# A change to a kernel

A Trainium2 kernel in Tile. Each change is traced through the code before it is run; then its result is given, and at the end why.

## The inputs

From the reference program:

~~~python
D_MODEL = 1024
BATCH = 1
SEQ = 512
DEPTH = 1
PLE_DIM = 256
BRANCH_WIDTH = 512
N_BRANCH = 3
SSM_WIDTH = BRANCH_WIDTH
SSM_GROUP = 16
SSM_GROUPS = SSM_WIDTH // SSM_GROUP
SSM_STATE = 64
DT_MIN = 1e-3
DT_MAX = 1e-1
CONV_WIDTH = BRANCH_WIDTH
CONV_TAPS = 3
HEAD_DIM = 64
N_Q_HEADS = BRANCH_WIDTH // HEAD_DIM
N_KV_HEADS = 2
GQA_GROUP = N_Q_HEADS // N_KV_HEADS
ATTN_WIDTH = N_Q_HEADS * HEAD_DIM
KV_WIDTH = N_KV_HEADS * HEAD_DIM
WINDOW = 128
BLOCK = WINDOW
ATTN_SCALE = 1.0 / math.sqrt(HEAD_DIM)
REL_BUCKETS = 32
REL_MAX_DIST = 128
FFN_HIDDEN = -(-8 * D_MODEL // (3 * 256)) * 256
RMS_EPS = 1e-6
IN_SIZES = (SSM_WIDTH, CONV_WIDTH, CONV_WIDTH, CONV_WIDTH, ATTN_WIDTH, KV_WIDTH, KV_WIDTH, N_BRANCH * D_MODEL)
IN_WIDTH = SSM_WIDTH + 3 * CONV_WIDTH + ATTN_WIDTH + 2 * KV_WIDTH + N_BRANCH * D_MODEL
kernel_name = "hybrid_s5_shortconv_swa_gated_trunk"
~~~

The reference program's inputs, by name, type and shape:

~~~text
x: float32 [1, 512, 1024]
p: float32 [1, 1, 512, 256]
rel_bias: float32 [32, 8]
norm_mix: float32 [1, 1024]
w_in: float32 [1, 1024, 5888]
ssm_lambda_re: float32 [1, 32, 64]
ssm_lambda_im: float32 [1, 32, 64]
ssm_b_re: float32 [1, 32, 64, 16]
ssm_b_im: float32 [1, 32, 64, 16]
ssm_c_re: float32 [1, 32, 16, 64]
ssm_c_im: float32 [1, 32, 16, 64]
ssm_d: float32 [1, 512]
ssm_log_dt: float32 [1, 32]
ssm_w_glu: float32 [1, 512, 512]
conv_w: float32 [1, 3, 512]
attn_sinks: float32 [1, 8]
w_branch: float32 [1, 3, 512, 1024]
w_out: float32 [1, 1024, 1024]
norm_ffn: float32 [1, 1024]
w_ffn_in: float32 [1, 1024, 5632]
w_ffn_out: float32 [1, 2816, 1024]
norm_ple: float32 [1, 1024]
w_ple_gate: float32 [1, 1024, 1024]
w_ple_proj: float32 [1, 256, 1024]
norm_final: float32 [1024]
~~~

## The kernel

This version passes the check below. Parts that the changes do not touch are left out, as marked.

~~~python
import math
from collections import deque
from contextlib import ExitStack
import concourse.bass as bass
import concourse.tile as tile
from concourse import mybir
from concourse._compat import with_exitstack
F32 = mybir.dt.float32
F32R = mybir.dt.float32r
I32 = mybir.dt.int32
AF = mybir.ActivationFunctionType
ALU = mybir.AluOpType
PSUM = bass.MemoryType.PSUM
DRAM = bass.MemoryType.DRAM
T = 512
D = 1024
KD = D // 128
FFN = 2816
EPS = 1e-6
NEG = -1.0e30
MAGIC = 12582912.0
TWO_PI_DN = 6.28318500518798828125
# ... lines 23 to 26 left out
C_ID = 0
C_OH = 128
C_CI = 512
C_CM = 576
C_KI = 640
C_SG = 649
C_SP = 650
C_HP = 651
C_NH = 652
C_N = 656
def _const_table():
# ... lines 38 to 49 left out
        else:
            c[32, C_OH + e] = NEG
    c[:, C_CI:C_CI + 64] = np.arange(64, dtype=np.float32)
    c[:, C_CM:C_CM + 64] = 1.0
    c[:, C_CM] = 0.0
    c[:, C_KI:C_KI + 9] = 8.0 - np.arange(9, dtype=np.float32)
    c[:64, C_SG] = -1.0
    c[64:, C_SG] = 1.0
    c[:, C_SP] = c[:, C_SG] * np.float32(TWO_PI_DN)
    c[:, C_HP] = np.float32(math.pi / 2)
    c[:, C_NH] = -0.5
    return c
@with_exitstack
def hybrid_trunk_kernel(
    ctx: ExitStack,
    tc: tile.TileContext,
    x, p, rel_bias, norm_mix, w_in, lam_re, lam_im, b_re, b_im, c_re, c_im, ssm_d, log_dt,
    w_glu, conv_w, sinks, w_branch, w_out, norm_ffn, w_ffn_in, w_ffn_out, norm_ple,
    w_ple_gate, w_ple_proj, norm_final, cst_in, out,
):
    nc = tc.nc
    pe, act, dve, pool, sp = nc.tensor, nc.scalar, nc.vector, nc.gpsimd, nc.sync
    x2 = x[0]
    out2 = out[0]
    ctx.enter_context(tc.manual_schedule(engines={mybir.EngineType.PE}))
    def open_pool(stack, name, bufs=1, **kw):
        return stack.enter_context(tc.tile_pool(name=name, bufs=bufs, **kw))
    const = open_pool(ctx, "const")
    gainp = open_pool(ctx, "gain")
    rawp = open_pool(ctx, "raw", 2)
    hla = open_pool(ctx, "hla", 4)
    hpool = open_pool(ctx, "hT")
    sm = open_pool(ctx, "sm", 4)
    dram = open_pool(ctx, "dram", space=DRAM)
    psz = open_pool(ctx, "psz", 5, space=PSUM)
    pst = open_pool(ctx, "pst", 3, space=PSUM)
    def ps_z():
        return psz.tile([128, 512], F32, tag="z", name="z")
    def ps_t():
        return pst.tile([128, 512], F32, tag="t", name="t")
    cst = const.tile([128, C_N], F32, tag="cst", name="cst")
    ident = cst[:, C_ID:C_ID + 128]
    def ccol(i, n=1):
        return cst[:, i:i + n]
    halves = []
    slabs = []
    def add_slab(ap, k, n, axis):
        s = len(slabs)
        slabs.append(dict(ap=ap, k=k, n=n, raw=None))
        cnt = 2 if k * n == 2048 else 1
        for i in range(cnt):
            halves.append(dict(s=s, i=i, cnt=cnt, axis=axis, hl=None))
    def kn(ap):
        return ap.rearrange("(k p) n -> p k n", p=128)
    W_IN = w_in[0]
    add_slab(kn(w_ple_proj[0]), 2, 1024, "n")
    Z_ORDER = [0, 2, 20, 16, 18, 8, 12, 4, 10, 14, 6]
    for c in Z_ORDER:
        add_slab(kn(W_IN[:, c * 128:c * 128 + 256]), 8, 256, "n")
    def add_gate(r, pair):
        c0 = 2816 + r * 1024 + pair * 256
        add_slab(kn(W_IN[:, c0:c0 + 256]), 8, 256, "n")
    def add_branch(r, pair):
        add_slab(kn(w_branch[0, r][:, pair * 256:pair * 256 + 256]), 4, 256, "n")
# ... lines 114 to 118 left out
    add_slab(kn(w_glu[0]), 4, 512, "n")
    add_gate(0, 1)
    add_branch(0, 0)
    add_branch(0, 1)
    for pair in (2, 3):
        add_gate(0, pair)
        add_branch(0, pair)
    for n in range(2):
        for kk in range(2):
            add_slab(kn(w_out[0][kk * 512:kk * 512 + 512, n * 512:n * 512 + 512]), 4, 512, "k")
    CHUNKS = [(0, 8), (8, 8), (16, 6)]
    for h0, hn in CHUNKS:
        for j in range(h0, h0 + hn, 2):
            for ab in range(2):
                c0 = ab * FFN + j * 128
                add_slab(kn(w_ffn_in[0][:, c0:c0 + 256]), 8, 256, "n")
        for n in range(2):
            for k0 in range(0, hn, 4):
                kq = min(4, hn - k0)
                r0 = (h0 + k0) * 128
                add_slab(kn(w_ffn_out[0][r0:r0 + kq * 128, n * 512:n * 512 + 512]), kq, 512, "k")
    for n in range(2):
        for kk in range(2):
            add_slab(kn(w_ple_gate[0][kk * 512:kk * 512 + 512, n * 512:n * 512 + 512]), 4, 512, "k")
    state = dict(split=0, load=0, next=0, slot=0, pools=[hla] * 4)
    def emit_load():
        s = slabs[state["load"]]
        state["load"] += 1
        t = rawp.tile([128, 2048], F32, tag="raw", name="raw")
        v = t[:, 0:s["k"] * s["n"]].rearrange("p (k n) -> p k n", k=s["k"])
        sp.dma_start(out=v, in_=s["ap"])
        s["raw"] = v
    def emit_split():
        h = halves[state["split"]]
        state["split"] += 1
        while state["load"] <= h["s"]:
            emit_load()
        s = slabs[h["s"]]
        k, n, i = s["k"], s["n"], h["i"]
        if h["cnt"] == 1:
            src = s["raw"]
        elif h["axis"] == "n":
            n //= 2
            src = s["raw"][:, :, i * n:(i + 1) * n]
        else:
            k //= 2
            src = s["raw"][:, i * k:(i + 1) * k, :]
        pl = state["pools"][state["slot"] % len(state["pools"])]
        state["slot"] += 1
        hi = pl.tile([128, 1024], F32R, tag="hi", name="hi").rearrange("p (k n) -> p k n", k=k)
        lo = pl.tile([128, 1024], F32R, tag="lo", name="lo").rearrange("p (k n) -> p k n", k=k)
        act.copy(out=hi, in_=src)
        dve.tensor_tensor(lo, src, hi.bitcast(F32), ALU.subtract)
        h["hl"] = (hi, lo)
        nxt = h["s"] + 2
        while state["load"] < min(nxt, len(slabs)):
            emit_load()
    def ensure(h):
        while state["split"] <= min(h, len(halves) - 1):
            emit_split()
    LOOK = [3]
    def take():
        h = state["next"]
        state["next"] += 1
        ensure(h + LOOK[0])
        return halves[h]["hl"]
    def split_ap(src, hi, lo):
        act.copy(out=hi, in_=src)
        dve.tensor_tensor(lo, src, hi.bitcast(F32), ALU.subtract)
    def mm3(ps, wh, wl, ah, al, first, last):
        pe.matmul(ps, wh, ah, start=first, stop=False)
        pe.matmul(ps, wh, al, start=False, stop=False)
        pe.matmul(ps, wl, ah, start=False, stop=last)
    peq = deque()
    def pump():
        if peq:
            peq.popleft()()
        if len(peq) > 6:
            peq.popleft()()
    def flush():
        while peq:
            peq.popleft()()
    def gemm_T(ps, hl, m0, ah, al, kn_, t0=0, t1=T):
        hi, lo = hl
        for k in range(kn_):
            mm3(ps[:, t0:t1], hi[:, k, m0:m0 + 128], lo[:, k, m0:m0 + 128],
                ah[:, k, t0:t1], al[:, k, t0:t1], k == 0, k == kn_ - 1)
            pump()
    bg = []
    def step():
        flush()
        for g in list(bg):
            try:
                next(g)
            except StopIteration:
                bg.remove(g)
    def drain():
        while bg or peq:
            step()
    def rstd_of(xt, junk):
        ss = sm.tile([128, 1], F32, tag="ss", name="ss")
        act.activation(out=junk, in_=xt, func=AF.Square, accum_out=ss)
        ms = sm.tile([128, 1], F32, tag="ms", name="ms")
        dve.tensor_scalar(ms, ss, 1.0 / D, EPS, ALU.mult, ALU.add)
        rs = sm.tile([128, 1], F32, tag="rs", name="rs")
        pool.tensor_tensor(rs, ms, ccol(C_NH), ALU.pow)
        return rs
    def norm_pre(np_, xt, gain):
        xn = np_.tile([128, D], F32, tag="xn", name="xn")
        rs = rstd_of(xt, xn)
        dve.scalar_tensor_tensor(xn, xt, rs, gain, ALU.mult, ALU.mult)
        return xn
    def norm_post(xn, dh, dl, t):
        for b in range(2):
            pt = ps_t()
            for k in range(4):
                pe.transpose(pt[:, k * 128:(k + 1) * 128], xn[:, (4 * b + k) * 128:(4 * b + k + 1) * 128], ident)
            v = pt.rearrange("p (k t) -> p k t", k=4)
            split_ap(v, dh[:, 4 * b:4 * b + 4, t * 128:(t + 1) * 128], dl[:, 4 * b:4 * b + 4, t * 128:(t + 1) * 128])
    def load_gain(v):
        g = gainp.tile([128, D], F32, tag="g", name="g")
        sp.dma_start(out=g, in_=v.partition_broadcast(128))
        return g
    def h_tiles():
        a = hpool.tile([128, KD, T], F32R, tag="h", name="h")
        b = hpool.tile([128, KD, T], F32R, tag="l", name="l")
        return a, b
    pp_d = dram.tile([T, D], F32, tag="pp", name="pp")
    su_d = dram.tile([512, 512], F32, tag="su", name="su")
    sy_d = dram.tile([512, 512], F32, tag="sy", name="sy")
    tb_d = dram.tile([128, 4 * 1536], F32, tag="tb", name="tb")
    bi_d = dram.tile([8, 384], F32, tag="bi", name="bi")
    pre = const.tile([128, 32, 9], F32, tag="pre", name="pre")
    pim = const.tile([128, 32, 9], F32, tag="pim", name="pim")
    mag8 = const.tile([128, 32], F32, tag="mag8", name="mag8")
    sink_b = const.tile([128, 8], F32, tag="sinkb", name="sink_b")
    vecs = const.tile([128, 16], F32, tag="vecs", name="vecs")
    ph1 = ExitStack()
    yp = open_pool(ph1, "yhl", 2, reuse_waits="tile")
    def y_tiles():
        a = yp.tile([128, 4, T], F32R, tag="yh", name="yh")
        b = yp.tile([128, 4, T], F32R, tag="yl", name="yl")
        return a, b
    st = ExitStack()
    stp = open_pool(st, "st", 2)
    pt_all = stp.tile([128, 4, 256], F32, tag="pin", name="pin", bufs=1)
    sp.dma_start(out=ident, in_=cst_in[:, C_ID:C_ID + 128])
    sp.dma_start(out=pt_all, in_=p[0, 0].rearrange("(t p) n -> p t n", p=128))
    emit_load()
    xts = []
    for t in range(4):
        xt = stp.tile([128, D], F32, tag="x", name="xt", bufs=3)
        sp.dma_start(out=xt, in_=x2[t * 128:(t + 1) * 128, :])
        xts.append(xt)
        if t == 0:
            sp.dma_start(out=cst[:, 128:C_N], in_=cst_in[:, 128:C_N])
            gain = load_gain(norm_mix[0])
    hTh, hTl = h_tiles()
    pTh = stp.tile([128, 2, T], F32R, tag="pth", name="pth", bufs=1)
    pTl = stp.tile([128, 2, T], F32R, tag="ptl", name="ptl", bufs=1)
    for k in range(2):
        pt = ps_t()
        for t in range(4):
            pe.transpose(pt[:, t * 128:(t + 1) * 128], pt_all[:, t, k * 128:(k + 1) * 128], ident)
        split_ap(pt, pTh[:, k], pTl[:, k])
    ensure(1)
    hl0, hl1 = halves[0]["hl"], halves[1]["hl"]
    state["next"] = 2
    xns = []
    def pp_tile(t):
        xns.append(norm_pre(stp, xts[t], gain))
        po = stp.tile([128, D], F32, tag="po", name="po")
        for n, (wh, wl) in enumerate((hl0, hl1)):
            ps = ps_z()
            for k in range(2):
                a, b = pTh[:, k, t * 128:(t + 1) * 128], pTl[:, k, t * 128:(t + 1) * 128]
                pe.matmul(ps, a, wh[:, k], start=(k == 0), stop=False)
                pe.matmul(ps, a, wl[:, k], start=False, stop=False)
                pe.matmul(ps, b, wh[:, k], start=False, stop=(k == 1))
            if n == 0:
                act.copy(out=po[:, 0:512], in_=ps)
            else:
                dve.tensor_copy(po[:, 512:1024], ps)
        sp.dma_start(out=pp_d[t * 128:(t + 1) * 128, :], in_=po)
    def post0(t):
        norm_post(xns[t], hTh, hTl, t)
    pp_tile(0)
    pp_tile(1)
    ensure(3)
    pp_tile(2)
    post0(0)
    pp_tile(3)
    post0(1)
    ensure(5)
    def exp_small(tp, o, xin, shp):
        xc = tp.tile(shp, F32, tag="e_xc", name="e_xc")
        tt = tp.tile(shp, F32, tag="e_tt", name="e_tt")
        nn = tp.tile(shp, F32, tag="e_n", name="e_n")
        r = tp.tile(shp, F32, tag="e_r", name="e_r")
        q = tp.tile(shp, F32, tag="e_q", name="e_q")
        sh = tp.tile(shp, I32, tag="e_sh", name="e_sh")
        m = MAGIC + 127.0
        dve.tensor_scalar(xc, xin, -87.0, 88.0, ALU.max, ALU.min)
        dve.tensor_scalar(tt, xc, 1.4426950408889634, m, ALU.mult, ALU.add)
        dve.tensor_scalar(nn, tt, -m, None, ALU.add)
        dve.tensor_scalar(sh, tt.bitcast(I32), 23, None, ALU.logical_shift_left)
        dve.scalar_tensor_tensor(r, nn, -0.693359375, xc, ALU.mult, ALU.add)
        dve.scalar_tensor_tensor(r, nn, 2.12194440e-4, r, ALU.mult, ALU.add)
        dve.tensor_scalar(q, r, 1.0 / 5040.0, 1.0 / 720.0, ALU.mult, ALU.add)
        dve.tensor_tensor(q, q, r, ALU.mult)
        for c in (1.0 / 120.0, 1.0 / 24.0, 1.0 / 6.0, 0.5, 1.0):
            dve.scalar_tensor_tensor(q, q, c, r, ALU.add, ALU.mult)
        dve.scalar_tensor_tensor(o, q, 1.0, sh.bitcast(F32), ALU.add, ALU.mult)
    def turns(t, n):
        dve.tensor_scalar(n, t, MAGIC, -MAGIC, ALU.add, ALU.add)
        dve.tensor_tensor(t, t, n, ALU.subtract)
        dve.scalar_tensor_tensor(n, t, -1.0, t, ALU.mult, ALU.max)
    def prep_gen(tp):
        vr = tp.tile([16, 128], F32, tag="vr", name="vr")
        act.dma_start(out=vr[0:4], in_=ssm_d[0].rearrange("(a b) -> a b", b=128))
        act.dma_start(out=vr[4:16], in_=conv_w[0].rearrange("k (a b) -> (k a) b", b=128))
        rb = tp.tile([64, 8], F32, tag="rb", name="rb")
# ... lines 341 to 343 left out
        lam = tp.tile([32, 2, 2, 64], F32, tag="lam", name="lam")
# ... lines 345 to 347 left out
        ldt = tp.tile([128, 32], F32, tag="ldt", name="ldt")
        act.dma_start(out=ldt, in_=log_dt[0].partition_broadcast(128))
        bt = tp.tile([32, 2, 1024], F32, tag="bt", name="bt")
        act.dma_start(out=bt[:, 0, :], in_=b_re[0].rearrange("g n p -> g (n p)"))
        act.dma_start(out=bt[:, 1, :], in_=b_im[0].rearrange("g n p -> g (n p)"))
        ctt = tp.tile([128, 4, 2, 64], F32, tag="ctt", name="ctt")
        act.dma_start(out=ctt[:, :, 0, :], in_=c_re[0].rearrange("(a g) p n -> (g p) a n", a=4))
        act.dma_start(out=ctt[:, :, 1, :], in_=c_im[0].rearrange("(a g) p n -> (g p) a n", a=4))
        yield
        ps = ps_t()
        pe.transpose(ps[:, 0:16], vr, ident[0:16, 0:16])
# ... lines 359 to 361 left out
        bo = tp.tile([8, 384], F32, tag="bo", name="bo")
# ... lines 363 to 367 left out
        lt = tp.tile([128, 2, 32], F32, tag="lt", name="lt")
# ... lines 369 to 374 left out
        T1 = tp.tile(S3, F32, tag="T1", name="T1")
        T2 = tp.tile(S3, F32, tag="T2", name="T2")
# ... lines 377 to 380 left out
        tabs = tp.tile([128, 4, 512], F32, tag="tabs", name="tabs")
# ... lines 382 to 387 left out
        act.mul(out=tabs[64:128, 3], in_=ps[0:64], mul=-1.0)
        yield
        LR, LI = lt[:, 0], lt[:, 1]
        S = [128, 32]
        def small(n):
            return tp.tile(S, F32, tag=n, name=n)
# ... lines 394 to 403 left out
        dve.scalar_tensor_tensor(f1, n1, -PI_C3, f1, ALU.mult, ALU.add)
        dve.tensor_scalar(f1, f1, INV_2PI, 0.5, ALU.mult, ALU.min)
        dve.tensor_scalar(f1, f1, -0.5, None, ALU.max)
        yield
        S9 = [128, 32, 9]
        tk = tp.tile(S9, F32, tag="tk", name="tk")
        nk = tp.tile(S9, F32, tag="nk", name="nk")
        mg = tp.tile(S9, F32, tag="mg", name="mg")
# ... lines 412 to 427 left out
        dve.tensor_tensor(f8, f8, n8, ALU.subtract)
        yield
        SC = [128, 32, 64]
        th = tp.tile(SC, F32, tag="bt", name="th")
        nh = tp.tile(SC, F32, tag="nh", name="nh")
        dve.tensor_tensor(th, f8.unsqueeze(2).to_broadcast(SC), ccol(C_CI, 64).unsqueeze(1).to_broadcast(SC), ALU.mult)
        turns(th, nh)
        for tg, off, kw in ((th, 1024, dict(scale=ccol(C_SP))), (nh, 512, dict(scale=-TWO_PI_DN, bias=ccol(C_HP)))):
            for ct in range(4):
                v = tg[:, ct * 8:ct * 8 + 8].rearrange("p g c -> p (g c)")
                act.activation(out=v, in_=v, func=AF.Sin, **kw)
            sp.dma_start(out=tb_d.rearrange("p (a n) -> p a n", a=4)[:, :, off:off + 512],
                         in_=tg.rearrange("p (a g) c -> p a (g c)", a=4))
        yield
        den, nr, cr, ci, t1 = small("den"), small("nr"), small("cr"), small("ci"), small("t1")
        a_re, a_im = pre[:, :, 7], pim[:, :, 7]
# ... lines 444 to 458 left out
        dve.tensor_scalar(sci, ci, ccol(C_SG), None, ALU.mult)
        yield
        m1 = tp.tile(S3, F32, tag="m1", name="m1")
        def bc(a):
            return a.unsqueeze(2).to_broadcast(S3)
        bb = tabs[:, 0].rearrange("p (g q) -> p g q", q=16)
        bs = tabs[:, 1].rearrange("p (g q) -> p g q", q=16)
        dve.tensor_tensor(bb, T1, bc(cr), ALU.mult)
        dve.tensor_tensor(m1, T2, bc(sci), ALU.mult)
        dve.tensor_tensor(bb, bb, m1, ALU.add)
        m2 = tp.tile(S3, F32, tag="m1", name="m1")
        dve.tensor_tensor(bs, T2, bc(scr), ALU.mult)
        dve.tensor_tensor(m2, T1, bc(ci), ALU.mult)
        dve.tensor_tensor(bs, bs, m2, ALU.subtract)
        yield
        for ct in range(4):
            sp.dma_start(out=tb_d[:, ct * 1536:ct * 1536 + 512].rearrange("p (a n) -> p a n", a=4),
                         in_=tabs[:, :, ct * 128:(ct + 1) * 128])
        yield
    pr = ExitStack()
    prp = open_pool(pr, "prep", side="right")
    bg.append(prep_gen(prp))
    step()
    def z_tile():
        hl = take()
        ps = ps_z()
        gemm_T(ps, hl, 0, hTh, hTl, KD)
        return ps
    def u_out(n, ps):
        uP = prp.tile([128, 8, 64], F32, tag="uP", name="uP", bufs=2)
        act.copy(out=uP, in_=ps.rearrange("p (c j) -> p j c", j=8))
        sp.dma_start(out=su_d[n * 128:(n + 1) * 128, :], in_=uP.rearrange("p j c -> p (j c)"))
    hu = [take(), take(), take()]
    pu = [ps_z() for _ in range(3)]
    gemm_T(pu[0], hu[0], 0, hTh, hTl, KD, 0, 256)
    post0(2)
    gemm_T(pu[1], hu[1], 0, hTh, hTl, KD, 0, 256)
    post0(3)
    step()
    gemm_T(pu[2], hu[2], 0, hTh, hTl, KD, 0, 256)
    st.close()
    for n in range(3):
        gemm_T(pu[n], hu[n], 0, hTh, hTl, KD, 256, 512)
        u_out(n, pu[n])
    step()
    u_out(3, z_tile())
    step()
    at = ExitStack()
    ap_ = open_pool(at, "attn")
    KH = [ap_.tile([128, T], F32R, tag=f"KH{v}", name="KH") for v in range(2)]
    KL = [ap_.tile([128, T], F32R, tag=f"KL{v}", name="KL") for v in range(2)]
    ps = z_tile()
    for v in range(2):
        src = ps[64 * v:64 * v + 64]
        for o in (0, 64):
            act.copy(out=KH[v][o:o + 64], in_=src)
            dve.tensor_tensor(KL[v][o:o + 64], src, KH[v][o:o + 64].bitcast(F32), ALU.subtract)
    step()
    ps = z_tile()
    vT = ap_.tile([128, T], F32, tag="vT", name="vT")
    act.copy(out=vT, in_=ps)
    bias = ap_.tile([128, 8, 256], F32, tag="bias", name="bias")
    bsrc = bi_d[:, :]
    sp.dma_start(out=bias, in_=bass.AP(tensor=bsrc.tensor, offset=bsrc.offset, ap=[[1, 128], [384, 8], [1, 256]]))
    vh = ap_.tile([128, 4, 128], F32R, tag="vh", name="vh")
    vl = ap_.tile([128, 4, 128], F32R, tag="vl", name="vl")
    step()
    Q = []
    for c in range(4):
# ... lines 528 to 533 left out
        for o in range(2):
            q = ap_.tile([128, T], F32R, tag=f"Q{2 * c + o}", name="Q")
# ... lines 536 to 538 left out
            dve.scalar_tensor_tensor(q[64 - 64 * o:128 - 64 * o], src, 0.125, hi.bitcast(F32), ALU.mult, ALU.subtract)
            Q.append(q)
        step()
    drain()
# ... lines 543 to 549 left out
    def qk_parts(u):
        kv, blk = u.kv, u.blk
        ks, kw, k0 = u.ks, u.kw, blk * 128 - (128 - u.ks)
        u.s = sfp.tile([128, 4, 256], F32, tag="s", name="s_t", bufs=4)
        u.mx = sm.tile([128, 4], F32, tag="mx", name="mx")
        def pair(pr_):
# ... lines 556 to 567 left out
            if pr_ == 0:
                return
            nm = sm.tile([128, 4], F32, tag="nm", name="nm")
            dve.tensor_scalar(nm, u.mx, -1.0, None, ALU.mult)
            dn = sm.tile([128, 4], F32, tag="dn", name="dn")
            sx = sm.tile([128, 4], F32, tag="sx", name="sx")
# ... lines 574 to 580 left out
            for h in range(4):
                dve.tensor_scalar(u.s[:, h, ks:256], u.s[:, h, ks:256], dn[:, h:h + 1], None, ALU.mult)
        return [lambda: pair(0), lambda: pair(1)]
    def tr_parts(u):
        u.PT = []
        def one(half):
            pt = ps_t()
            for h in range(4):
                pe.transpose(pt[:, h * 128:(h + 1) * 128], u.s[:, h, half * 128:(half + 1) * 128], ident)
            Ph = sfp.tile([128, 512], F32R, tag=f"Ph{half}", name="Ph")
            Pl = sfp.tile([128, 512], F32R, tag=f"Pl{half}", name="Pl")
            split_ap(pt, Ph, Pl)
            u.PT.append((u.blk - 1 + half, Ph, Pl))
        return [lambda h=h: one(h) for h in range(u.ks // 128, 2)]
    def pv_parts(u):
        def go():
            kv, blk = u.kv, u.blk
            po = ps_t()
            for i, (kb, Ph, Pl) in enumerate(u.PT):
                wv = vh[:, kb, 64 * kv:64 * kv + 64]
                wl = vl[:, kb, 64 * kv:64 * kv + 64]
                mm3(po[0:64], wv, wl, Ph, Pl, i == 0, i == len(u.PT) - 1)
            pv = po[0:64].rearrange("p (a b t) -> p b a t", a=2, b=2)
            for o in range(2):
                dh = yah[64 * o:64 * o + 64, 2 * kv:2 * kv + 2, blk * 128:(blk + 1) * 128]
                dl = yal[64 * o:64 * o + 64, 2 * kv:2 * kv + 2, blk * 128:(blk + 1) * 128]
                split_ap(pv[:, o], dh, dl)
        return [go]
    units = []
    for blk in range(4):
        for kv in range(2):
            u = Unit()
            u.kv, u.blk, u.ks = kv, blk, (0 if blk else 128)
            u.kw = 256 - u.ks
            units.append(u)
    def attn_gen():
        n = len(units)
        for i in range(n + 4):
            if 0 <= i - 4:
                peq.extend(pv_parts(units[i - 4]))
            if 0 <= i - 3 < n:
                peq.extend(tr_parts(units[i - 3]))
            if i < n:
                peq.extend(qk_parts(units[i]))
            yield
    bg.append(attn_gen())
    step()
    for pair in range(2):
        cc, acc = [], []
        for i in range(2):
            ps = z_tile()
            c = cvp.tile([128, T], F32, tag="cc", name="cc", bufs=2)
            act.copy(out=c, in_=ps)
            cc.append(c)
            step()
        for i in range(2):
            ch = 2 * pair + i
            ps = z_tile()
            v = cvp.tile([128, T + 2], F32, tag="v", name="v")
            dve.memset(v[:, 0:2], 0.0)
            dve.tensor_tensor(v[:, 2:T + 2], ps, cc[i], ALU.mult)
            a = cvp.tile([128, T], F32, tag="acc", name="acc", bufs=2)
            def tap(k):
                return vecs[:, 4 + 4 * k + ch:5 + 4 * k + ch]
            dve.tensor_scalar(a, v[:, 0:T], tap(0), None, ALU.mult)
            dve.scalar_tensor_tensor(a, v[:, 1:T + 1], tap(1), a, ALU.mult, ALU.add)
            dve.scalar_tensor_tensor(a, v[:, 2:T + 2], tap(2), a, ALU.mult, ALU.add)
            acc.append(a)
            step()
        for i in range(2):
# ... lines 651 to 659 left out
    merged = mp.tile([128, KD, T], F32, tag="merged", name="merged")
# ... lines 661 to 663 left out
    dbuf = sp_.tile([128, 8, 8, 16], F32, tag="D", name="dbuf", bufs=1)
    pool.memset(dbuf, 0.0)
    ybox = []
    SE = [128, 8, 8, 16]
    SC = [128, 8, 64]
    def ssm_gen(ct):
        rows = slice(ct * 128, (ct + 1) * 128)
        g0 = ct * 8
        tb = sp_.tile([128, 512], F32, tag="tb", name="tb")
        sp.dma_start(out=tb, in_=tb_d[:, ct * 1536:ct * 1536 + 512])
        uu = sp_.tile(SC, F32, tag="uu", name="uu")
# ... lines 675 to 677 left out
        def t3(i):
            return tb[:, i * 128:(i + 1) * 128].rearrange("p (g q) -> p g q", q=16)
        def t4(i):
            return t3(i).unsqueeze(2).to_broadcast(SE)
        def p4(tab, m0):
            return tab[:, g0:g0 + 8, m0:m0 + 8].unsqueeze(3).to_broadcast(SE)
        yield
        E = sp_.tile(SE, F32, tag="EW", name="E", bufs=3)
        tmp = sp_.tile(SE, F32, tag="ewt", name="ewt", bufs=1)
        dve.tensor_tensor(E, t4(0), p4(pre, 1), ALU.mult)
        pool.tensor_tensor(tmp, t4(1), p4(pim, 1), ALU.mult)
        dve.tensor_tensor(E, E, tmp, ALU.add)
        yield
        kps = ps_t()
        ET = sp_.tile([128, 8, 128], F32, tag="ET", name="ET", bufs=1)
        def k_one(g):
            pe.matmul(kps[:, g * 16:(g + 1) * 16], E[:, g].rearrange("p m q -> p (m q)"), t3(2)[:, g],
                      start=True, stop=True)
            if g == 7:
                ko = sp_.tile([128, 128], F32, tag="ko", name="ko")
                act.copy(out=ko, in_=kps[:, 0:128])
                for i in range(8):
                    sp.dma_start(out=dbuf[0:128 - 16 * i, i].rearrange("p g q -> p (g q)"), in_=ko[16 * i:128])
        def e_tr(b):
            pt = ps_t()
            for g in range(4):
                pe.transpose(pt[:, g * 128:(g + 1) * 128], E[:, 4 * b + g].rearrange("p m q -> p (m q)"), ident)
            act.copy(out=ET[:, 4 * b:4 * b + 4].rearrange("p g n -> p (g n)"), in_=pt)
        for b in range(2):
            peq.append(lambda b=b: e_tr(b))
        for g in range(0, 8, 2):
            peq.append(lambda g=g: (k_one(g), k_one(g + 1)))
        W = sp_.tile(SE, F32, tag="EW", name="W", bufs=3)
        tmp = sp_.tile(SE, F32, tag="ewt", name="ewt", bufs=1)
# ... lines 712 to 714 left out
        mt = sp_.tile(SC, F32, tag="mt", name="mt", bufs=1)
        dve.tensor_tensor(mt, mag8[:, g0:g0 + 8].unsqueeze(2).to_broadcast(SC),
                          ccol(C_CM, 64).unsqueeze(1).to_broadcast(SC), ALU.mult)
        cs = sp_.tile([128, 2, 512], F32, tag="cs", name="cs", bufs=1)
        sp.dma_start(out=cs, in_=tb_d[:, ct * 1536 + 512:(ct + 1) * 1536].rearrange("p (a n) -> p a n", a=2))
        cosT = cs[:, 0].rearrange("p (g c) -> p g c", g=8)
        sinT = cs[:, 1].rearrange("p (g c) -> p g c", g=8)
        yield
        vps = ps_t()
        v3 = vps.rearrange("p (g c) -> p g c", g=8)
        box = {}
        def v_one(g):
            pe.matmul(vps[:, g * 64:(g + 1) * 64], ET[:, g], uu[:, g], start=True, stop=True)
            if g < 7:
                return
            vsw = sp_.tile(SC, F32, tag="sa", name="vsw")
            act.copy(out=vsw[0:64], in_=v3[64:128])
            act.copy(out=vsw[64:128], in_=v3[0:64])
            G = sp_.tile(SC, F32, tag="sb", name="G")
# ... lines 734 to 736 left out
            R = sp_.tile(SC, F32, tag="sa", name="R")
            dve.tensor_tensor_scan(R.rearrange("p g c -> p (g c)"), mt.rearrange("p g c -> p (g c)"),
                                   G.rearrange("p g c -> p (g c)"), 0.0, ALU.mult, ALU.add)
            gsw = sp_.tile(SC, F32, tag="sc", name="gsw")
            act.copy(out=gsw[0:64], in_=R[64:128])
            act.copy(out=gsw[64:128], in_=R[0:64])
            sv = sp_.tile(SC, F32, tag="sb", name="sv")
# ... lines 744 to 748 left out
        for g in range(0, 8, 2):
            peq.append(lambda g=g: (v_one(g), v_one(g + 1)))
        yield
        Dg = sp_.tile(SE, F32, tag="EW", name="Dg", bufs=3)
        act.copy(out=Dg, in_=dbuf.rearrange("p i g q -> p g i q"))
        yield
        yield
        yps = ps_t()
        def y_one(g):
            o = yps[:, g * 64:(g + 1) * 64]
            pe.matmul(o, W[:, g].rearrange("p i q -> p (i q)"), box["sv"][:, g], start=True, stop=False)
            pe.matmul(o, Dg[:, g].rearrange("p i q -> p (i q)"), uu[:, g], start=False, stop=True)
            if g < 7:
                return
            ys = sp_.tile(SC, F32, tag="ya", name="ys", bufs=1)
            act.copy(out=ys, in_=yps.rearrange("p (g c) -> p g c", g=8))
            for i in range(8):
                sp.dma_start(out=sy_d[rows, i * 64:(i + 1) * 64].rearrange("(g q) c -> q g c", q=16),
                             in_=ys[16 * i:16 * i + 16])
            un = sp_.tile(SC, F32, tag="un", name="un", bufs=1)
            sp.dma_start(out=un, in_=su_d[rows, :].rearrange("p (j c) -> p j c", j=8))
            yr = sp_.tile(SC, F32, tag="yb", name="yr", bufs=1)
            sp.dma_start(out=yr, in_=sy_d[rows, :].rearrange("p (i c) -> p i c", i=8))
            box["un"], box["yr"] = un, yr
        for g in range(8):
            peq.append(lambda g=g: y_one(g))
        yield
        yield
        yield
        un, yr = box["un"], box["yr"]
        yc = sp_.tile(SC, F32, tag="ya", name="yc", bufs=1)
        dve.scalar_tensor_tensor(yc, un[:, ::-1, :], vecs[:, ct:ct + 1], yr, ALU.mult, ALU.add)
        qq = sp_.tile(SC, F32, tag="un", name="qq", bufs=1)
        pool.tensor_tensor(qq, yc, yc, ALU.mult)
        dve.tensor_scalar(qq, qq, 0.044715, 1.0, ALU.mult, ALU.add)
        dve.tensor_tensor(qq, qq, yc, ALU.mult)
        act.activation(out=qq, in_=qq, func=AF.Sigmoid, scale=1.5957691216057308)
        yu = sp_.tile([128, T], F32, tag="yb", name="yu", bufs=1)
        dve.tensor_tensor(yu.rearrange("p (c i) -> p i c", i=8)[:, ::-1, :], yc, qq, ALU.mult)
        if not ybox:
            ybox.append(y_tiles())
        split_ap(yu, ybox[0][0][:, ct], ybox[0][1][:, ct])
        yield
    slot_n = [0]
    SSM_SLOTS = {0: 0, 4: 1, 8: 2, 12: 3}
    def slot():
        if slot_n[0] in SSM_SLOTS:
            bg.append(ssm_gen(SSM_SLOTS[slot_n[0]]))
        slot_n[0] += 1
        step()
    def gates():
        r = []
        for i in range(2):
            ps = z_tile()
            sg = sgp[0].tile([128, T], F32, tag="sg", name="sg", bufs=sgp[1])
            act.activation(out=sg, in_=ps, func=AF.Sigmoid)
            r.append(sg)
            slot()
        return r
    def branch(d0, sgs, yh, yl, mode, mh=None, ml=None):
        hl = take()
        for i in range(2):
            d = d0 + i
            ps = ps_z()
            gemm_T(ps, hl, i * 128, yh, yl, 4)
            if mode == 0:
                dve.tensor_tensor(merged[:, d], ps, sgs[i], ALU.mult)
                continue
            dve.tensor_tensor(sgs[i], ps, sgs[i], ALU.mult)
            dve.tensor_tensor(merged[:, d], merged[:, d], sgs[i], ALU.add)
            if mode == 2:
                split_ap(merged[:, d], mh[:, d], ml[:, d])
        slot()
    slot()
    for d0 in range(0, 8, 2):
        branch(d0, gates(), ych, ycl, 0)
    for d0 in range(0, 8, 2):
        branch(d0, gates(), yah, yal, 1)
    sg0 = gates()
    drain()
    ysh, ysl = ybox[0]
    yfh, yfl = y_tiles()
    h_glu = [take(), take()]
    for m in range(4):
        ps = ps_z()
        gemm_T(ps, h_glu[m // 2], (m % 2) * 128, ysh, ysl, 4)
        sg = sp_.tile([128, T], F32, tag="sa", name="gs")
        act.activation(out=sg, in_=ps, func=AF.Sigmoid)
        yv = sp_.tile([128, T], F32, tag="sc", name="yv")
        dve.tensor_tensor(yv, ysh[:, m].bitcast(F32), ysl[:, m].bitcast(F32), ALU.add)
        dve.tensor_tensor(yv, yv, sg, ALU.mult)
        split_ap(yv, yfh[:, m], yfl[:, m])
    sst.close()
    sgp[0], sgp[1] = mp, 4
    mst = ExitStack()
    mhp = open_pool(mst, "mhl", side="right")
    mh = mhp.tile([128, KD, T], F32R, tag="mh", name="mh")
    ml = mhp.tile([128, KD, T], F32R, tag="ml", name="ml")
    sg1 = gates()
    branch(0, sg0, yfh, yfl, 2, mh, ml)
    branch(2, sg1, yfh, yfl, 2, mh, ml)
    for d0 in (4, 6):
        branch(d0, gates(), yfh, yfl, 2, mh, ml)
    mg_st.close()
    ph1.close()
    xp = open_pool(ctx, "xres")
    hlb = open_pool(ctx, "hlb", 3)
    state["pools"] = [hla] * 4 + [hlb] * 3
    state["slot"] = 3
    xr = xp.tile([128, 4, D], F32, tag="xr", name="xr")
    sp.dma_start(out=xr, in_=x2.rearrange("(t p) d -> p t d", p=128))
    wk = open_pool(ctx, "work", 2)
    gain = load_gain(norm_ffn[0])
    def accum(t, n, ps):
        dst = xr[:, t, n * 512:(n + 1) * 512]
        dve.tensor_tensor(dst, ps, dst, ALU.add)
    def td_mm(ps, ah, al, kk, ts, hi, lo, k, last, ns=slice(0, 512)):
        pe.matmul(ps, ah[:, kk, ts], hi[:, k, ns], start=(kk == 0), stop=False)
        pe.matmul(ps, ah[:, kk, ts], lo[:, k, ns], start=False, stop=False)
        pe.matmul(ps, al[:, kk, ts], hi[:, k, ns], start=False, stop=last)
    def td_outer_k(ah, al, kn_, n):
        pss = [ps_z() for _ in range(4)]
        for h in range(kn_ // 2):
            hi, lo = take()
            for t in range(4):
                for k in range(2):
                    kk = 2 * h + k
                    td_mm(pss[t], ah, al, kk, slice(t * 128, (t + 1) * 128), hi, lo, k, kk == kn_ - 1)
        for t in range(4):
            accum(t, n, pss[t])
    def td_gemm(ah, al, kn_, pre_fn=None, post_fn=None):
        td_outer_k(ah, al, kn_, 0)
        if pre_fn is None:
            td_outer_k(ah, al, kn_, 1)
            return
        h0 = state["next"]
        nh = kn_ // 2
        state["next"] += nh
        for t in range(4):
            ensure(h0 + nh - 1 + t)
            ps = ps_z()
            for kk in range(kn_):
                hi, lo = halves[h0 + kk // 2]["hl"]
                td_mm(ps, ah, al, kk, slice(t * 128, (t + 1) * 128), hi, lo, kk % 2, kk == kn_ - 1)
                if kk == 2 and t >= 2:
                    post_fn(t - 2)
            accum(t, 1, ps)
            pre_fn(t)
    class Norm:
        def __init__(self, gain):
            self.gain, self.xn, self.h = gain, {}, None
        def pre(self, t):
            self.xn[t] = norm_pre(wk, xr[:, t], self.gain)
        def post(self, t):
            if self.h is None:
                self.h = h_tiles()
            norm_post(self.xn[t], self.h[0], self.h[1], t)
    nf = Norm(gain)
    td_gemm(mh, ml, 8, nf.pre, nf.post)
    mst.close()
    fst = ExitStack()
    fp = open_pool(fst, "ffn")
    gain = load_gain(norm_ple[0])
    npl = Norm(gain)
    for ci, (h0, hn) in enumerate(CHUNKS):
        gh = fp.tile([128, 8, T], F32R, tag="gh", name="gh")
        gl = fp.tile([128, 8, T], F32R, tag="gl", name="gl")
        for j in range(0, hn, 2):
            sil = []
            first = ci == 0 and j == 0
            if first:
                hTh, hTl = nf.h
                hls, pf = [], []
                for i in range(4):
                    hls.append(take())
                    ps = ps_z()
                    pf.append(ps)
                    gemm_T(ps, hls[i], 0, hTh, hTl, KD, 0, 256)
                    if i in (0, 2):
                        nf.post(2 + i // 2)
            for i in range(2):
                if first:
                    ps = pf[i]
                    gemm_T(ps, hls[i], 0, hTh, hTl, KD, 256, 512)
                else:
                    ps = z_tile()
                s = fp.tile([128, T], F32, tag="sil", name="sil", bufs=3)
                act.activation(out=s, in_=ps, func=AF.Silu)
                sil.append(s)
            for i in range(2):
                if first:
                    ps = pf[2 + i]
                    gemm_T(ps, hls[2 + i], 0, hTh, hTl, KD, 256, 512)
                else:
                    ps = z_tile()
                dve.tensor_tensor(sil[i], ps, sil[i], ALU.mult)
                split_ap(sil[i], gh[:, j + i], gl[:, j + i])
        if ci == 2:
            td_gemm(gh, gl, hn, npl.pre, npl.post)
        else:
            td_gemm(gh, gl, hn)
    fst.close()
    ep = open_pool(ctx, "ple")
    gain = load_gain(norm_final)
    ppt = ep.tile([128, 4, D], F32, tag="ppt", name="ppt")
    sp.dma_start(out=ppt, in_=pp_d.rearrange("(t p) d -> p t d", p=128))
    xg = ep.tile([128, 4, D], F32, tag="xg", name="xg")
    ssq = ep.tile([128, 4, 4], F32, tag="ssq", name="ssq")
    ah, al = npl.h
    def finish(t, ps, c0, w, si):
        cs = slice(c0, c0 + w)
        sg = ep.tile([128, 512], F32, tag="pg", name="pg", bufs=3)
        act.activation(out=sg[:, 0:w], in_=ps, func=AF.Sigmoid)
        dve.tensor_tensor(sg[:, 0:w], sg[:, 0:w], ppt[:, t, cs], ALU.mult)
        dve.tensor_tensor(xr[:, t, cs], xr[:, t, cs], sg[:, 0:w], ALU.add)
        act.activation(out=sg[:, 0:w], in_=xr[:, t, cs], func=AF.Square, accum_out=ssq[:, t, si:si + 1])
        dve.tensor_tensor(xg[:, t, cs], xr[:, t, cs], gain[:, cs], ALU.mult)
    for n in range(2):
        h0 = state["next"]
        state["next"] += 4
        for t in range(4):
            ensure(h0 + 3 + t)
            ts = slice(t * 128, (t + 1) * 128)
            pieces = [(0, 512)] if n == 0 or t < 3 else [(0, 256), (256, 256)]
            for pi, (c0, w) in enumerate(pieces):
                ps = ps_z()
                for kk in range(8):
                    hi, lo = halves[h0 + kk // 2]["hl"]
                    td_mm(ps[:, 0:w], ah, al, kk, ts, hi, lo, kk % 2, kk == 7, slice(c0, c0 + w))
                    if n == 0 and t < 2 and kk == 3:
                        npl.post(2 + t)
                finish(t, ps[:, 0:w], n * 512 + c0, w, n + pi)
            if n == 0:
                continue
            ss = sm.tile([128, 1], F32, tag="ss", name="ss")
            dve.tensor_tensor(ss, ssq[:, t, 0:1], ssq[:, t, 1:2], ALU.add)
            if len(pieces) == 2:
                dve.tensor_tensor(ss, ss, ssq[:, t, 2:3], ALU.add)
            ms = sm.tile([128, 1], F32, tag="ms", name="ms")
            dve.tensor_scalar(ms, ss, 1.0 / D, EPS, ALU.mult, ALU.add)
            rs = sm.tile([128, 1], F32, tag="rs", name="rs")
            pool.tensor_tensor(rs, ms, ccol(C_NH), ALU.pow)
            for hf in range(2):
                cs = slice(hf * 512, hf * 512 + 512)
                if hf == 0:
                    act.activation(out=xg[:, t, cs], in_=xg[:, t, cs], func=AF.Copy, scale=rs)
                else:
                    dve.tensor_scalar(xg[:, t, cs], xg[:, t, cs], rs, None, ALU.mult)
                sp.dma_start(out=out2[t * 128:(t + 1) * 128, cs], in_=xg[:, t, cs])
_INS = ['x', 'p', 'rel_bias', 'norm_mix', 'w_in', 'ssm_lambda_re', 'ssm_lambda_im', 'ssm_b_re', 'ssm_b_im',
        'ssm_c_re', 'ssm_c_im', 'ssm_d', 'ssm_log_dt', 'ssm_w_glu', 'conv_w', 'attn_sinks', 'w_branch', 'w_out',
        'norm_ffn', 'w_ffn_in', 'w_ffn_out', 'norm_ple', 'w_ple_gate', 'w_ple_proj', 'norm_final']
_OUTS = [((1, 512, 1024), 'float32')]
def kernel(**inputs):
    import numpy as _np
    import concourse.bacc as _bacc
    import concourse.tile as _tile
    from concourse import mybir as _mybir
    from concourse.bass_utils import run_bass_kernel_spmd as _run
    nc = _bacc.Bacc("TRN2", target_bir_lowering=False, num_devices=1)
    arrays, args = {}, []
    named = [(n, inputs[n]) for n in _INS] + [("shape_consts", _const_table())]
    for name, a in named:
        a = _np.ascontiguousarray(a)
        arrays[f"in_{name}_dram"] = a
        args.append(nc.dram_tensor(f"in_{name}_dram", a.shape, _mybir.dt.from_np(a.dtype), kind="ExternalInput").ap())
    for i, (shape, dtype) in enumerate(_OUTS):
        dt = _mybir.dt.from_np(_np.dtype(dtype))
        args.append(nc.dram_tensor(f"out_{i}_dram", shape, dt, kind="ExternalOutput").ap())
    with _tile.TileContext(nc) as tc:
        hybrid_trunk_kernel(tc, *args)
    r = _run(nc, [arrays], core_ids=[0])
    got = tuple(r.results[0][f"out_{i}_dram"] for i in range(len(_OUTS)))
    return got[0]
~~~

## The check

Each version is built for the chip and then run in the instruction-level simulator with its race detector on. The run must end, and the outputs must be finite and agree with the reference within bounds. A version can fail by a data race, a semaphore race, a deadlock, NaN or inf, wrong values, a read of memory that it has not written, or a refusal by the build. The simulator fills memory that was never written with NaN and refuses most reads of bytes that still belong to an earlier tile. Tile gives a tile its slot at its first write; tiles of one tag take their slots in the order in which the code first writes them, while other ready work may be reordered; a deadlock over slots is found when the kernel is built.

## Change 1, to the kernel above

~~~diff
--- before.py
+++ after.py
@@ -71,7 +71,7 @@
     pe, act, dve, pool, sp = nc.tensor, nc.scalar, nc.vector, nc.gpsimd, nc.sync
     x2 = x[0]
     out2 = out[0]
-    ctx.enter_context(tc.manual_schedule(engines={mybir.EngineType.PE}))
+    ctx.enter_context(tc.manual_schedule())
     def open_pool(stack, name, bufs=1, **kw):
         return stack.enter_context(tc.tile_pool(name=name, bufs=bufs, **kw))
     const = open_pool(ctx, "const")
@@ -140,7 +140,7 @@
     for n in range(2):
         for kk in range(2):
             add_slab(kn(w_ple_gate[0][kk * 512:kk * 512 + 512, n * 512:n * 512 + 512]), 4, 512, "k")
-    state = dict(split=0, load=0, next=0, slot=0, pools=[hla] * 4)
+    state = dict(split=0, load=0, next=0, top=0, slot=0, pools=[hla] * 4)
     def emit_load():
         s = slabs[state["load"]]
         state["load"] += 1
@@ -176,12 +176,21 @@
     def ensure(h):
         while state["split"] <= min(h, len(halves) - 1):
             emit_split()
-    LOOK = [3]
+    def group(n):
+        h = state["next"]
+        state["next"] += n
+        state["top"] = h + len(state["pools"]) - 1
+        ensure(h + n - 1)
+        return h
+    def ahead(n=1):
+        ensure(min(state["split"] + n - 1, state["top"]))
     def take():
-        h = state["next"]
-        state["next"] += 1
-        ensure(h + LOOK[0])
+        h = group(1)
+        ensure(state["top"])
         return halves[h]["hl"]
+    def take_n(n):
+        h = group(n)
+        return [halves[h + i]["hl"] for i in range(n)]
     def split_ap(src, hi, lo):
         act.copy(out=hi, in_=src)
         dve.tensor_tensor(lo, src, hi.bitcast(F32), ALU.subtract)
@@ -223,11 +232,15 @@
         rs = sm.tile([128, 1], F32, tag="rs", name="rs")
         pool.tensor_tensor(rs, ms, ccol(C_NH), ALU.pow)
         return rs
-    def norm_pre(np_, xt, gain):
+    def norm_a(np_, xt):
         xn = np_.tile([128, D], F32, tag="xn", name="xn")
-        rs = rstd_of(xt, xn)
+        return xn, rstd_of(xt, xn)
+    def norm_b(a, xt, gain):
+        xn, rs = a
         dve.scalar_tensor_tensor(xn, xt, rs, gain, ALU.mult, ALU.mult)
         return xn
+    def norm_pre(np_, xt, gain):
+        return norm_b(norm_a(np_, xt), xt, gain)
     def norm_post(xn, dh, dl, t):
         for b in range(2):
             pt = ps_t()
@@ -281,12 +294,14 @@
         for t in range(4):
             pe.transpose(pt[:, t * 128:(t + 1) * 128], pt_all[:, t, k * 128:(k + 1) * 128], ident)
         split_ap(pt, pTh[:, k], pTl[:, k])
-    ensure(1)
-    hl0, hl1 = halves[0]["hl"], halves[1]["hl"]
-    state["next"] = 2
+    hl0, hl1 = take_n(2)
     xns = []
+    n0 = {}
+    def na(t):
+        n0[t] = norm_a(stp, xts[t])
+    def nb(t):
+        xns.append(norm_b(n0[t], xts[t], gain))
     def pp_tile(t):
-        xns.append(norm_pre(stp, xts[t], gain))
         po = stp.tile([128, D], F32, tag="po", name="po")
         for n, (wh, wl) in enumerate((hl0, hl1)):
             ps = ps_z()
@@ -302,14 +317,22 @@
         sp.dma_start(out=pp_d[t * 128:(t + 1) * 128, :], in_=po)
     def post0(t):
         norm_post(xns[t], hTh, hTl, t)
+    na(0)
+    na(1)
+    nb(0)
     pp_tile(0)
+    nb(1)
+    ahead()
     pp_tile(1)
-    ensure(3)
+    na(2)
+    nb(2)
+    post0(0)
     pp_tile(2)
-    post0(0)
+    na(3)
+    nb(3)
+    post0(1)
     pp_tile(3)
-    post0(1)
-    ensure(5)
+    ahead()
     def exp_small(tp, o, xin, shp):
         xc = tp.tile(shp, F32, tag="e_xc", name="e_xc")
         tt = tp.tile(shp, F32, tag="e_tt", name="e_tt")
@@ -488,7 +511,7 @@
         uP = prp.tile([128, 8, 64], F32, tag="uP", name="uP", bufs=2)
         act.copy(out=uP, in_=ps.rearrange("p (c j) -> p j c", j=8))
         sp.dma_start(out=su_d[n * 128:(n + 1) * 128, :], in_=uP.rearrange("p j c -> p (j c)"))
-    hu = [take(), take(), take()]
+    hu = take_n(3)
     pu = [ps_z() for _ in range(3)]
     gemm_T(pu[0], hu[0], 0, hTh, hTl, KD, 0, 256)
     post0(2)
@@ -775,6 +798,7 @@
         yield
         yield
         yield
+        yield
         un, yr = box["un"], box["yr"]
         yc = sp_.tile(SC, F32, tag="ya", name="yc", bufs=1)
         dve.scalar_tensor_tensor(yc, un[:, ::-1, :], vecs[:, ct:ct + 1], yr, ALU.mult, ALU.add)
@@ -790,7 +814,7 @@
         split_ap(yu, ybox[0][0][:, ct], ybox[0][1][:, ct])
         yield
     slot_n = [0]
-    SSM_SLOTS = {0: 0, 4: 1, 8: 2, 12: 3}
+    SSM_SLOTS = {0: 0, 5: 1, 10: 2, 15: 3}
     def slot():
         if slot_n[0] in SSM_SLOTS:
             bg.append(ssm_gen(SSM_SLOTS[slot_n[0]]))
@@ -828,7 +852,7 @@
     drain()
     ysh, ysl = ybox[0]
     yfh, yfl = y_tiles()
-    h_glu = [take(), take()]
+    h_glu = take_n(2)
     for m in range(4):
         ps = ps_z()
         gemm_T(ps, h_glu[m // 2], (m % 2) * 128, ysh, ysl, 4)
@@ -854,7 +878,7 @@
     xp = open_pool(ctx, "xres")
     hlb = open_pool(ctx, "hlb", 3)
     state["pools"] = [hla] * 4 + [hlb] * 3
-    state["slot"] = 3
+    state["slot"] = 4
     xr = xp.tile([128, 4, D], F32, tag="xr", name="xr")
     sp.dma_start(out=xr, in_=x2.rearrange("(t p) d -> p t d", p=128))
     wk = open_pool(ctx, "work", 2)
@@ -881,11 +905,10 @@
         if pre_fn is None:
             td_outer_k(ah, al, kn_, 1)
             return
-        h0 = state["next"]
         nh = kn_ // 2
-        state["next"] += nh
+        h0 = group(nh)
         for t in range(4):
-            ensure(h0 + nh - 1 + t)
+            ahead()
             ps = ps_z()
             for kk in range(kn_):
                 hi, lo = halves[h0 + kk // 2]["hl"]
@@ -918,9 +941,9 @@
             first = ci == 0 and j == 0
             if first:
                 hTh, hTl = nf.h
-                hls, pf = [], []
+                hls, pf = take_n(4), []
                 for i in range(4):
-                    hls.append(take())
+                    ahead()
                     ps = ps_z()
                     pf.append(ps)
                     gemm_T(ps, hls[i], 0, hTh, hTl, KD, 0, 256)
@@ -964,10 +987,9 @@
         act.activation(out=sg[:, 0:w], in_=xr[:, t, cs], func=AF.Square, accum_out=ssq[:, t, si:si + 1])
         dve.tensor_tensor(xg[:, t, cs], xr[:, t, cs], gain[:, cs], ALU.mult)
     for n in range(2):
-        h0 = state["next"]
-        state["next"] += 4
+        h0 = group(4)
         for t in range(4):
-            ensure(h0 + 3 + t)
+            ahead()
             ts = slice(t * 128, (t + 1) * 128)
             pieces = [(0, 512)] if n == 0 or t < 3 else [(0, 256), (256, 256)]
             for pi, (c0, w) in enumerate(pieces):
~~~

### Trace

1. The hunks, in order.
 - `manual_schedule()` loses its `engines` argument, so the written order is taken to bind ACT, DVE, Pool and SP as it already binds PE.
 - `state` gains `top`. `LOOK` becomes `group`, `ahead`, `take`, `take_n` (tags `hi`/`lo`, `raw`).
 - `norm_pre` is split into `norm_a`/`norm_b` (tags `xn`, `ss`, `ms`, `rs`).
 - The first halves come from `take_n(2)`; the `pp_tile`/`post0` sequence is reordered.
 - `hu` and `h_glu` use `take_n`.
 - `ssm_gen` gains a `yield`; `SSM_SLOTS` moves to 0, 5, 10, 15.
 - `state["slot"]` is 4 where it was 3.
 - `td_gemm`, the first FFN group and the last loop use `group`/`ahead`.

2. With every engine in written order, trouble needs a cycle: a first write waits for a slot whose last reader is written later, and that reader in turn needs something queued behind the write. An inversion alone is not enough. The tags in the steps below are tested for both parts.

3. Weight halves, start. `take_n(2)` gives h=0, top=0+4-1=3, split to 1. Each of the two `ahead()` calls evaluates `ensure(min(split, 3))`: half 2, then half 3. `hu = take_n(3)`: h=2, top=5, split to 4. Half 4 takes the slot of half 0, whose readers, all four `pp_tile`s, stand above it. The next `take` has h=5 and top=8, evicting 4 at the latest; pu[2]'s matmuls are written by then. In the steady state a take of h evicts h-1, which is consumed.

4. The pool switch. The last `branch` takes half b and splits to b+3, so `hla` holds b..b+3. With slot=4 the next three halves, b+4..b+6, go to `hlb` and b+7 goes to `hla`. The first `take` in `td_outer_k` has h=b+1 and top=b+7, evicting b: consumed. From there half j evicts j-7. `td_gemm` with `pre_fn`: h0, top=h0+6; the previous take had split to h0+5, so one `ahead()` adds h0+6 in place of h0-1 and the others do nothing. Halves h0..h0+3 survive all four t. `take_n(4)` then splits h0+7 over h0, finished. Its `ahead()` calls stop at h0+10, over h0+3. The last loop has the same arithmetic, capped by `len(halves) - 1`.

5. `raw` has two slots. Slab s+1 loads after the first split of slab s, and by then both splits of s-1 are written. SP waits only for earlier instructions here.

6. Tag `x`, three slots, four loads in one loop. xt[3] on SP waits for xt[0], read by `na(0)` and `nb(0)`, which are written later: an inversion. Do those need SP work behind xt[3]? `gain` and the constants were loaded at t == 0, slab 0 by the first `emit_load()`, xt[1] before xt[3]. Halves 0 and 1 both come from slab 0; slab 1 is behind xt[3] but is first split by the first `ahead()`, after `nb(0)`. No cycle.

7. Tag `xn`, two slots. `na(2)` writes the third tile with Square on ACT, ahead of `post0(0)`, which reads xn[0]: a second inversion. PE reaches those transposes after `pp_tile(1)`, whose evacuations are before `na(2)`. Their `t` banks are the third of three and the one from the first `pt`, whose `split_ap` is earlier. So PE finishes with nothing from ACT beyond the Square, and ACT then runs. `na(3)` against `post0(1)`: PE must first do `pp_tile(2)` and needs the `t` banks of p's second `pt` and of post0(0)'s first, both evacuated before `na(3)` on ACT. That one resolves too.

8. `ssm_gen` by step: 1 loads, 2 E, 3 W and the k/e closures, 4 v closures, 5 Dg, 7 y closures, 11 the tail. A new one starts at the older one's step 6. EW has three slots: E0, W0, Dg0, then E1 at 7 over E0 (read by 4) and W1 at 8 over W0. `step()` flushes first, so W0's `y_one` matmuls precede W1. `ya`: yc0 at 11 replaces ys0, and ys1 is written after step 12 begins. `un` and `yb` follow the same dates. `box["un"]` exists by 8. `mt`, `cs` and `ET` of the next stage come at 8 or later, their old readers by 5.

9. Does the tail's `y_tiles()` find a slot? `yp` has two, held by `yah` and `ych`. The tail of ct 0 runs at slot index 10. Branch mode 0 occupies indices 1 to 12, and its d0=6 matmuls on `ych` are written after index 11: a fourth inversion. ACT stops at the copy into `ysh`. PE still has gate 1 of d0=6 and the branch. Both halves were split when gate 0 was taken (h to h+3). The branch banks reuse those of gate 1 and the first branch product of d0=4, evacuated earlier. ct 1's y closures, pumped in, use W, Dg, sv and uu from before index 10; yps takes a bank that ACT has already emptied. PE therefore finishes with `ych`, and ACT resumes.

10. That step relies on `ysh` receiving the slot of `ych`. `yah` is read through mode 1, long after, and waiting for it would close a cycle through the gate splits. `pv_parts` probably writes `yah` first, so strict rotation would choose it. Slots come from a free pool, which hands over the one released first: `ych`. The definitions of both tiles are left out.

11. Remaining places. `nf.post`/`npl.post` write `h` after the old `h` is fully read in written order. wk's `xn`: post(0) precedes pre(2). z: four pf banks of five, and `ahead()` uses no PSUM. Attention: tr(i-4) is written before qk(i) takes its `s`. The new names are plain Python, and operands are unchanged. Hidden lines that define `sgp` or might use `LOOK` cannot be judged.

12. Weighed up: four inversions, each resolved by PE work that needs nothing behind the blocked instruction. The riskiest access is the first `split_ap` into `ybox[0]` at index 10, resolved by `branch(d0, gates(), ych, ycl, 0)` on PE. A deadlock there is the main residual risk; a pass is expected.

Verdict before the run: it passes the check (chance of passing: 72 in 100).

### Result

The version passed the check.

## Why change 1 passed

A near version deadlocked:

~~~text
DeadlockException: Deadlock detected!
Tile t_401 (needed by I-402, InstMatmult from kernel.py::235) is waiting for a slot of tag 't' (without tag= or offset=, a tile's tag is its name) of pool 'pst' (bufs=3); all of that tag's slots are held by t_356, t_363, t_394.
Tile hi_319 (needed by I-321, InstTensorCopy from kernel.py::170) is waiting for a slot of tag 'hi' (without tag= or offset=, a tile's tag is its name) of pool 'hla' (bufs=4); all of that tag's slots are held by hi_196, hi_202, hi_286, hi_292.
If the tiles on a line above must be live at the same time, raise bufs= for their tag or give some of them another tag.
  line 1018, in kernel: with _tile.TileContext(nc) as tc:
~~~

From that version to this one (the hunks that bear on the fault; 10 others are left out):

~~~diff
--- before.py
+++ after.py
@@ -177,10 +177,19 @@
         while state["split"] <= min(h, len(halves) - 1):
             emit_split()
-    LOOK = [3]
+    def group(n):
+        h = state["next"]
+        state["next"] += n
+        state["top"] = h + len(state["pools"]) - 1
+        ensure(h + n - 1)
+        return h
+    def ahead(n=1):
+        ensure(min(state["split"] + n - 1, state["top"]))
     def take():
-        h = state["next"]
-        state["next"] += 1
-        ensure(h + LOOK[0])
+        h = group(1)
+        ensure(state["top"])
         return halves[h]["hl"]
+    def take_n(n):
+        h = group(n)
+        return [halves[h + i]["hl"] for i in range(n)]
     def split_ap(src, hi, lo):
         act.copy(out=hi, in_=src)
@@ -303,12 +318,20 @@
     def post0(t):
         norm_post(xns[t], hTh, hTl, t)
+    na(0)
+    na(1)
+    nb(0)
     pp_tile(0)
+    nb(1)
+    ahead()
     pp_tile(1)
-    ensure(3)
+    na(2)
+    nb(2)
+    post0(0)
     pp_tile(2)
-    post0(0)
+    na(3)
+    nb(3)
+    post0(1)
     pp_tile(3)
-    post0(1)
-    ensure(5)
+    ahead()
     def exp_small(tp, o, xin, shp):
         xc = tp.tile(shp, F32, tag="e_xc", name="e_xc")
@@ -489,5 +512,5 @@
         act.copy(out=uP, in_=ps.rearrange("p (c j) -> p j c", j=8))
         sp.dma_start(out=su_d[n * 128:(n + 1) * 128, :], in_=uP.rearrange("p j c -> p (j c)"))
-    hu = [take(), take(), take()]
+    hu = take_n(3)
     pu = [ps_z() for _ in range(3)]
     gemm_T(pu[0], hu[0], 0, hTh, hTl, KD, 0, 256)
~~~

The riskiest place is `hu`: three weight halves held while `post0(2)` and `post0(3)` also need ACT.

The near version wrote `hu = [take(), take(), take()]` with `LOOK = [3]`. Its second `take()` has h=3 and calls `ensure(6)`. Counting ids, `hi_196`, `hi_202` are halves 2 and 3, `hi_286`, `hi_292` halves 4 and 5, and `hi_319` is half 6. Half 6 needs half 2's slot, whose last reads are the 256 to 512 `gemm_T` on `pu[0]`, written after `post0(3)`. ACT stops at I-321. PE runs on to I-402, the second transpose block of `post0(3)`. It needs a `t` bank, and `t_356`, `t_363` (`post0(2)`) and `t_394` await copies queued on ACT behind I-321. PE waits for ACT and ACT for PE.

The earlier passing kernel has the same takes, but names only PE in `manual_schedule`, so ACT's evacuations could move ahead (likely; not printed).

Now `ensure(h + n - 1)` in `group` with `take_n(3)` stops at half 4, which takes half 0's slot, already read. Halves 5 to 8 are split by the later `take()`, after the last `pu` matmuls.

The rule, from message and code: in written order, a first write must not wait for a reader that needs work queued behind that write.

On a chip. No chip run of this version is shown, and a pass in the simulator leaves that open.

The trace in hindsight. One claim is false by the printed code, though it does not change the verdict: step 12 says that all four inversions are resolved by PE work, but xt[0] in step 6 is read by `na(0)` on ACT and by `nb(0)` on DVE, so that inversion is resolved by ACT, Pool and DVE. Step 3 decided the case: split to 4 for h=2, then h=5 with top=8 after `pu[2]`'s matmuls, all recounted right. It states the safe order without noting that splitting to 6 would close a cycle through the `t` banks. Step 12 instead ranked `ybox[0]` as riskiest; the near version's message does not name it. Steps 9 and 10 rest on left-out tile definitions and on a guess that the free pool "hands over the one released first". The pass shows that no deadlock arises there. It also settles the doubt in step 11 that hidden lines "might use `LOOK`" on any path that ran.

To carry over. When a change binds more engines to written order, check for each prefetch whose slot it takes, whether that tile's last reader is written later, and whether that reader's engine needs PSUM evacuations queued behind the prefetch.
